# A change to a kernel

A Trainium2 kernel in raw Bass. Each change is traced through the code before it is run; then its result is given, and at the end why.

## The inputs

From the reference program:

~~~python
D_MODEL = 1024
BATCH = 1
SEQ = 256
DEPTH = 1
EPS = 1e-6
POOL_WINDOWS = (2, 4, 8, 16)
N_POOL_GROUPS = len(POOL_WINDOWS)
POOL_WIDTH = D_MODEL // 2
POOL_GC = POOL_WIDTH // N_POOL_GROUPS
HEAD_DIM = 64
N_Q_HEADS = (D_MODEL // 2) // HEAD_DIM
N_KV_HEADS = 2
GROUP = N_Q_HEADS // N_KV_HEADS
ATTN_WIDTH = N_Q_HEADS * HEAD_DIM
KV_WIDTH = N_KV_HEADS * HEAD_DIM
WINDOW = 128
BLOCK = 128
NEG_INF = -1e30
ROPE_THETA = 500000.0
ROT_DIM = HEAD_DIM // 4
N_BRANCHES = 2
GATE_WIDTH = N_BRANCHES * D_MODEL
IN_SPLITS = (POOL_WIDTH, POOL_WIDTH + ATTN_WIDTH, POOL_WIDTH + ATTN_WIDTH + KV_WIDTH,
             POOL_WIDTH + ATTN_WIDTH + 2 * KV_WIDTH)
IN_WIDTH = POOL_WIDTH + ATTN_WIDTH + 2 * KV_WIDTH + GATE_WIDTH
D_FF = 4 * D_MODEL
DEPTH_2 = 2
GRID_W = 64
CTX_LEN = 256
N_MIXERS = 3
FFN_HIDDEN = -(-8 * D_MODEL // (3 * 256)) * 256
CONV_WIDTH = 3
MLA_HEADS = D_MODEL // 64
MLA_Q_LORA = 3 * D_MODEL // 4
MLA_KV_LORA = D_MODEL // 4
MLA_NOPE = 64
MLA_ROPE = 32
def setup_inputs(seed=0):
    out = dict(first_inputs(seed))
    for name, value in second_inputs(seed + 1).items():
        if name != "x":
            out[name + "_2"] = value
    return out
def setup_inputs(seed=0):
    import zlib
    import numpy as np
    out = dict(_drawn_inputs(seed))
    spreads = {}
    factors = {'b_in': 3.151,
     'attn_sinks': 4.764,
     'ctx_2': 24.871,
     'norm_mix_g_2': 6.808,
     'norm_ffn_g_2': 64.0,
     'conv_b_2': 64.0,
     'mla_q_norm_g_2': 64.0,
     'mla_w_q_up_2': 10.459,
     'mla_kv_norm_g_2': 64.0,
     'mla_qn_nope_g_2': 64.0,
     'mla_qn_rope_g_2': 64.0,
     'mla_kn_nope_g_2': 64.0,
     'mla_kn_rope_g_2': 64.0,
     'c_ctx_2': 3.572,
     'mla_w_in_2': 2.849,
     'mla_w_kv_up_2': 2.822,
     'mla_w_out_2': 2.831}
    for name, (base, spread) in spreads.items():
        noise = np.random.default_rng([zlib.crc32(name.encode()), seed]).standard_normal(out[name].shape)
        drawn = base * np.exp(spread * noise) if base else spread * noise
        out[name] = jnp.asarray(drawn.astype(out[name].dtype))
    for name, factor in factors.items():
        out[name] = (out[name] * factor).astype(out[name].dtype)
    return out
~~~

## The kernel

This version passes the check below. Parts that the changes do not touch are left out, as marked.

~~~python
import contextlib
from collections import Counter
import concourse.bass as bass
import numpy as np
from concourse import mybir
P = 128
D = 1024
KT = D // P
SEQ = 256
NT = SEQ // P
CHUNK = 4096
COLS = 512
# ... lines 13 to 16 left out
HD = 64
# ... lines 18 to 23 left out
MH = 16
GH = 4
NOPE, ROPE, VD = 64, 32, 64
QK = NOPE + ROPE
QL, KVL = 768, 256
QKT, KVT = QL // P, KVL // P
KEYS = 2 * SEQ
SECTIONS = (
# ... lines 32 to 38 stand in the diff
X_UPDATES = 16
COL_NAMES = (("g_mix", KT), ("g_mlp", KT), ("pool_scale", 4), ("norm_mix", 2 * KT), ("norm_ffn", 2 * KT),
             ("q_norm", QKT), ("kv_norm", KVT), ("conv_k0", KT), ("conv_k1", KT), ("conv_k2", KT), ("conv_b", KT),
             ("cond", 2 * KT), ("mod_b", 64))
# ... lines 43 to 60 left out
class Count:
    def __init__(self):
        self.n, self.turn, self.per = Counter(), None, {}
    def at(self, name, back=0):
        value = self.n[name] - back
        assert value >= 0, name
        if self.turn is not None and self.per.get(name):
            assert value > 0, name
            return self.turn * self.per[name] + value
        return value
    def step(self, name, k=1):
        self.n[name] += k
        return self.at(name)
    @contextlib.contextmanager
    def loop(self, eng, turns, **per):
        start = Counter(self.n)
        with eng.Fori(0, turns) as i:
            self.turn, self.per = i, per
            yield i
        for name in set(self.n) | set(per):
            assert self.n[name] - start[name] == per.get(name, 0), (name, self.n[name] - start[name], per)
            self.n[name] = start[name] + turns * per.get(name, 0)
        self.turn, self.per = None, {}
def build(nc, a, out):
    f32, f32r = mybir.dt.float32, mybir.dt.float32r
    ACT, ALU, AX = mybir.ActivationFunctionType, mybir.AluOpType, mybir.AxisListType
    base = -(-nc.sbuf_base // 64) * 64
    def at(name, shape, offset, dtype=f32):
        return nc.alloc_sbuf_tensor_at(name, shape, dtype, offset=base + offset)
    K = 1024
# ... lines 91 to 94 left out
    ACT0 = 104 * K
# ... lines 96 to 112 left out
    stat = at("stat", [P, 160], M1 + 6 * K + 64 + 512)
    coef = at("coef", [P, 4, KT, 2], M1 + 6 * K + 64 + 512 + 640)
    PH = M1 + 6 * K + 64 + 512 + 640 + 256
# ... lines 116 to 151 left out
    ql_hi = at("ql_hi", [P, QKT, SEQ], PH + 16 * K, f32r)
    ql_lo = at("ql_lo", [P, QKT, SEQ], PH + 22 * K, f32r)
    kvl_hi = at("kvl_hi", [P, KVT, KEYS], PH + 28 * K, f32r)
    kvl_lo = at("kvl_lo", [P, KVT, KEYS], PH + 32 * K, f32r)
    q_nat = at("q_nat", [P, NT, QL], PH + 36 * K)
    kv_nat = at("kv_nat", [P, 2 * NT, KVL], PH + 42 * K)
    pe = at("pe", [P, 2 * NT, ROPE], PH + 46 * K)
    pe_t = at("pe_t", [P, 2 * NT, ROPE], PH + 46 * K + 512)
    w_pe = at("w_pe", [P, KT, ROPE], PH)
    w_pe_hi = at("w_pe_hi", [P, KT, ROPE], PH + 1 * K, f32r)
    w_pe_lo = at("w_pe_lo", [P, KT, ROPE], PH + 2 * K, f32r)
    o_nat = at("o_nat", [P, NT, D], PH)
    qg = at("qg", [P, NT, GH, QK], PH + 36 * K)
    sq = at("sq", [P, 2 * NT * GH * NOPE], PH + 39 * K)
# ... lines 166 to 171 stand in the diff
    prT = at("prT", [P, 2, 4, P], XN0 + 4 * K)
    h3_hi = at("h3_hi", [P, 2, 4, SEQ], PH + 16 * K, f32r)
    h3_lo = at("h3_lo", [P, 2, 4, SEQ], PH + 24 * K, f32r)
    silu3 = at("silu3", [P, 2, 256], PH + 32 * K)
# ... lines 176 to 186 left out
    NM, LS, ES, RD = 48, 64, 80, 96
    MX, NSINK, EPSC = 112, 120, 128
    GQ = 0
    bank = [nc.alloc_psum_tensor(f"bank{i}", [P, COLS], f32) for i in range(4)]
    turned = [nc.alloc_psum_tensor(f"turned{i}", [P, COLS], f32) for i in range(2)]
    mod_ps = nc.alloc_psum_tensor("mod_ps", [P, COLS], f32)
    small = nc.alloc_psum_tensor("small", [P, COLS], f32)
    S = nc.alloc_semaphore
    loaded = [S("loaded0"), S("loaded1")]
    hi_ready = S("hi_ready")
    lo_ready = S("lo_ready")
    lo_ready_pool = S("lo_ready_pool")
# ... lines 199 to 207 left out
    gemm_done = S("gemm_done")
    gemm_read = S("gemm_read")
    tr_done = S("tr_done")
    tr_read = S("tr_read")
# ... lines 212 to 230 left out
    negmax_ready = S("negmax_ready")
    probs_ready = S("probs_ready")
    scores_done = S("scores_done")
    pv_done = S("pv_done")
# ... lines 235 to 244 left out
    wpe_lo = S("wpe_lo")
    pe_root = S("pe_root")
    pe_sum = S("pe_sum")
    sq_ready = S("sq_ready")
# ... lines 249 to 256 stand in the diff
            n = Count()
            def load(section, k, width):
                c = n.step("chunk")
                slot = (n.n["chunk"] - 1) % 2
                if n.n["chunk"] > 2:
                    sp.wait_ge(lo_ready, 2 * n.at("chunk", 2))
                    sp.wait_ge(lo_ready_pool, 2 * n.at("chunk", 2))
                src = a[section][k] if isinstance(k, int) else a[section][bass.ds(k, 1)].rearrange("o p n -> (o p) n")
                sp.dma_start(raw[:, slot, 0:width], src).then_inc(loaded[slot], 16)
            for t in range(NT):
                sp.dma_start(x[:, t, :], a["x"][t * P:(t + 1) * P, :]).then_inc(x_loaded[t], 16)
            sp.dma_start(tab[:, :], a["tab"]).then_inc(const_loaded, 16)
            sp.dma_start(cols[:, :], a["cols"]).then_inc(const_loaded, 16)
# ... lines 270 to 275 stand in the diff
                turns = (chunks - first) // 2
                if turns:
                    with n.loop(sp, turns, chunk=2) as i:
                        load(section, i * 2 + first, width)
                        load(section, i * 2 + first + 1, width)
                if (chunks - first) % 2:
                    load(section, chunks - 1, width)
            for t in range(NT):
                sp.wait_ge(x_ready, X_UPDATES)
                sp.dma_start(out[t * P:(t + 1) * P, :], x[:, t, :]).then_inc(out_done, 16)
            sp.wait_ge(out_done, 16 * NT)
# ... lines 287 to 305 stand in the diff
            def chunk():
                n.step("chunk")
                split_half(1)
                return (n.n["chunk"] - 1) % 2
# ... lines 310 to 312 left out
            def weights(s, j0, j1):
                return w_hi[:, s, j0:j1], w_lo[:, s, j0:j1]
            rot = {"first": 0, "banks": 4}
            def rotation(banks):
                if n.n["unit"]:
                    te.wait_ge(gemm_read, n.at("unit"))
                rot["first"], rot["banks"] = n.n["unit"], banks
            def unit():
                n.step("unit")
                if n.n["unit"] > rot["banks"]:
                    te.wait_ge(gemm_read, n.at("unit", rot["banks"]))
                return bank[(n.n["unit"] - 1 - rot["first"]) % rot["banks"]]
            def product(dst, terms, second=None, also=None, before_last=None):
                for j, ((sh, sl), (mh, ml)) in enumerate(terms):
                    if before_last and j == len(terms) - 1:
                        before_last()
                    if j == second:
                        split_half(0)
                        if also:
                            also()
                    te.matmul(dst, sh, mh, start=(j == 0), stop=False)
                    te.matmul(dst, sh, ml, start=False, stop=False)
                    last = te.matmul(dst, sl, mh, start=False, stop=(j == len(terms) - 1))
                return last
# ... lines 337 to 339 left out
            def turn(pieces):
                n.step("tr")
                if n.n["tr"] > 2:
                    te.wait_ge(tr_read, n.at("tr", 2))
                dst = turned[(n.n["tr"] - 1) % 2]
# ... lines 345 to 387 left out
            for k, width in enumerate((COLS, COLS, 256)):
                s = chunk()
                for t in range(NT):
# ... lines 391 to 393 left out
                    product(b[:, 0:width], [(act_rows(t, k), weights(s, k * width, (k + 1) * width)) for k in range(KT)],
                            second=0 if width < COLS else 4 if t == 0 else None).then_inc(gemm_done, 1)
# ... lines 396 to 596 left out
            def gate_up(apart=False):
                s = chunk()
                for f in range(2):
                    for part in range(2):
# ... lines 601 to 610 left out
                        else:
                            product(b[:, :].rearrange("p (s t) -> p s t", s=2), [(cols_of[k], moving(k)) for k in range(KT)],
                                    second=half).then_inc(gemm_done, 1)
                if apart:
                    te.wait_ge(norm_ready, n.step("norm", 4))
                    for f in range(2):
                        for part in range(2):
                            cols_of = [weights(s, k * COLS + part * 256 + f * P, k * COLS + part * 256 + (f + 1) * P) for k in range(KT)]
                            product(bank[2 * f + part][:, SEQ:2 * SEQ], [(cols_of[k], (act_hi[:, 1, k, :], act_lo[:, 1, k, :])) for k in range(KT)]
                                    ).then_inc(gemm_done, 1)
            def down0(s, kts, cb, tt):
                b = unit()
                q, t = tt // NT, slice((tt % NT) * P, (tt % NT + 1) * P)
                product(b[:, :], [((h2_hi[:, k, q, t], h2_lo[:, k, q, t]),
                                   weights(s, (kts * cb + k) * COLS, (kts * cb + k + 1) * COLS)) for k in range(kts)],
                        second=0 if cb == 1 and tt == 0 else None,
                        before_last=last_feature if cb == tt == 0 else None).then_inc(gemm_done, 1)
# ... lines 628 to 655 left out
            for t in range(NT):
                b = unit()
                product(b[:, :], [(act_rows(t, k), weights(s, k * COLS, (k + 1) * COLS)) for k in range(KT)],
                        second=4 if t == 0 else None).then_inc(gemm_done, 1)
# ... lines 660 to 663 left out
            for tt in range(2 * NT):
# ... lines 665 to 668 left out
                product(b[:, first:COLS], [(act_rows(tt, k), weights(s, k * COLS + first, (k + 1) * COLS)) for k in range(KT)],
                        second=4 if tt == 0 else None).then_inc(gemm_done, 1)
# ... lines 671 to 677 left out
            last.then_inc(gemm_done, 1)
            mod_product()
            for t in range(NT):
                te.wait_ge(xn_ready, n.step("xn"))
                turn([xn[:, t, j * P:(j + 1) * P] for j in range(4)])
                turn([xn[:, t, j * P:(j + 1) * P] for j in range(4, QKT)])
            mod_gate(1)
            mod_product()
            for q in range(2):
                te.wait_ge(xn_ready, n.step("xn", 2))
# ... lines 688 to 740 stand in the diff
                    turn([o_nat[:, t, (4 * half + j) * P:(4 * half + j + 1) * P] for j in range(4)])
            te.wait_ge(tr_read, n.at("tr"))
            rotation(4)
# ... lines 744 to 747 left out
            def gate_up1(first=False):
                s = chunk()
                for t in range(NT):
# ... lines 751 to 753 left out
                    product(b[:, :], [(act_rows(t, j), weights(s, j * COLS, (j + 1) * COLS)) for j in range(KT)],
                            second=4 if t == 0 else None).then_inc(gemm_done, 1)
# ... lines 756 to 759 left out
            def down1(p, kts):
                s = chunk()
                for cb in range(2):
                    for t in range(NT):
                        b = unit()
                        product(b[:, :], [((h3_hi[:, p, k, t * P:(t + 1) * P], h3_lo[:, p, k, t * P:(t + 1) * P]),
                                           weights(s, (kts * cb + k) * COLS, (kts * cb + k + 1) * COLS)) for k in range(kts)],
                                second=0 if cb == 1 and t == 0 else None).then_inc(gemm_done, 1)
            def group1(p):
# ... lines 769 to 772 left out
                te.wait_ge(tr_read, n.at("tr", 2))
# ... lines 774 to 782 left out
            te.wait_ge(tr_read, n.at("tr"))
            down1(0, 4)
            turn_hidden1(1, 0, 4)
            te.wait_ge(tr_read, n.at("tr"))
            down1(1, 2)
            assert n.n["chunk"] == STREAM, (n.n["chunk"], STREAM)
# ... lines 789 to 795 stand in the diff
                    return
                s = (c - 1) % 2
                turns = 16 * ((c + 1) // 2)
                if n.turn is not None:
                    turns = n.turn * (8 * n.per["split"]) + turns
                act.wait_ge(loaded[s], turns)
                if n.n["unit"]:
# ... lines 803 to 810 stand in the diff
                    if n.n["ss"]:
                        act.wait_ge(ss_done, n.at("ss"))
                    act.activation(junk, src, ACT.Square, accum_out=stat[:, SS + k:SS + k + 1]).then_inc(ss_done, 1)
                    n.step("ss")
                act.wait_ge(ss_done, n.at("ss"))
                for src, junk, k in sources:
                    act.activation(stat[:, RT + k:RT + k + 1], stat[:, SS + k:SS + k + 1], ACT.Sqrt,
                                   bias=stat[:, EPSC:EPSC + 1], scale=1.0 / width).then_inc(root_ready, 1)
            def rows_out(dst, src, k):
                act.wait_ge(rstd_ready, n.step("rstd"))
                act.activation(dst, src, ACT.Copy, scale=stat[:, RS + k:RS + k + 1]).then_inc(xn_ready, 1)
                n.step("xn")
            def scaled_hi(dsts):
                for dst in dsts:
                    n.step("tr")
                    n.step("scaled")
                    act.wait_ge(tr_read, n.at("tr"))
                    k = (n.n["scaled"] - 1) % 2
                    act.activation(dst, scaled[:, k, 0:int(np.prod(dst.shape[1:]))].rearrange("p (a b) -> p a b", a=dst.shape[1]),
                                   ACT.Copy).then_inc(norm_hi, 1)
            def plain_hi(dst):
# ... lines 832 to 834 left out
                width = int(np.prod(dst.shape[1:]))
                act.activation(dst, turned[k][:, 0:width].rearrange("p (a b) -> p a b", a=dst.shape[1]), ACT.Copy).then_inc(tr_hi, 1)
# ... lines 837 to 842 left out
            def mod_copy(gate_row=None):
# ... lines 844 to 849 left out
                act.activation(mod_row[0:4, :], mod_ps[0:4, :], ACT.Copy).then_inc(mod_row_ready, 1)
# ... lines 851 to 858 left out
            act.dma_start(proj[:, 1, :], a["b_in"].rearrange("(o n) -> o n", o=1).to_broadcast([P, IN_W])).then_inc(bias_loaded, 16)
# ... lines 860 to 866 left out
            act.activation(cond_w[:, :, 0:3:2], cond_s[:, :].rearrange("p (k s) -> p k s", s=2), ACT.Copy).then_inc(cond_hi, 1)
# ... lines 868 to 877 left out
            def exps(u):
# ... lines 879 to 883 left out
                for e in range(2):
                    last = act.activation(prob[:, u % 4, e, 0:nk], score[:, u % 2, e, 0:nk], ACT.Exp,
                                          bias=stat[:, NM + 2 * u + e:NM + 2 * u + e + 1],
# ... lines 887 to 1059 left out
            def silu_chunk(early=False):
                split()
                for f in range(2):
                    n.step("unit")
                    act.wait_ge(gemm_done, n.at("unit"))
# ... lines 1065 to 1072 left out
                    act.activation(h2_hi[:, k, :, :], h2[:, f, :].rearrange("p (s t) -> p s t", s=2), ACT.Copy).then_inc(h_hi, 1)
# ... lines 1074 to 1093 left out
            act.activation(w_pe_hi[:, :, :], w_pe[:, :, :], ACT.Copy).then_inc(wpe_hi, 1)
# ... lines 1095 to 1100 left out
            for t in range(NT):
                rows_out(xn[:, t, 0:QL], q_nat[:, t, :], t)
            for tt in range(2 * NT):
                rows_out(kv_nat[:, tt, :], kv_nat[:, tt, :], 4 + tt)
            act.wait_ge(pe_sum, 1)
            act.activation(stat[:, RT + 8:RT + 12], stat[:, SS + 8:SS + 12], ACT.Sqrt, bias=stat[:, EPSC:EPSC + 1],
                           scale=1.0 / ROPE).then_inc(pe_root, 1)
            split()
# ... lines 1109 to 1143 stand in the diff
                    act.activation(kgT[:, :, tt * P:(tt + 1) * P], turned[k][0:QK, :].rearrange("p (h t) -> p h t", h=GH),
                                   ACT.Copy).then_inc(tr_read, 1)
                for t in range(NT):
                    act.wait_ge(tr_done, n.step("tr"))
# ... lines 1148 to 1163 stand in the diff
            for cb in range(2):
                split()
                n.step("unit", 2)
            for t in range(NT):
# ... lines 1168 to 1170 left out
            def silu_rows(k):
                split()
                for t in range(NT):
                    act.wait_ge(gemm_done, n.step("unit"))
# ... lines 1175 to 1198 left out
            split()
        @block.vector
        def _(ve):
            n = Count()
# ... lines 1203 to 1215 stand in the diff
            rot = {"first": 0, "banks": 4}
            def rotation(banks):
                rot["first"], rot["banks"] = n.n["unit"], banks
            def unit():
                ve.wait_ge(gemm_done, n.step("unit"))
                return bank[(n.n["unit"] - 1 - rot["first"]) % rot["banks"]]
            def recips(ks):
                for k in ks:
                    ve.wait_ge(root_ready, n.step("root"))
                    ve.reciprocal(stat[:, RS + k:RS + k + 1], stat[:, RT + k:RT + k + 1]).then_inc(rstd_ready, 1)
                    n.step("rstd")
            def scaled_rows(items):
# ... lines 1228 to 1232 left out
                before = None
                for gain, shift, hi, lo in items:
# ... lines 1235 to 1238 left out
                    dst = scaled[:, k, 0:m * w].rearrange("p (a b) -> p a b", a=m)
# ... lines 1240 to 1247 left out
                    last.then_inc(tr_read, 1)
                    if before:
                        lower(*before)
                    before = (hi, lo)
                lower(*before)
            def plain_rows(hi, lo):
# ... lines 1254 to 1257 left out
                ve.tensor_tensor(lo, turned[b][:, 0:m * w].rearrange("p (a b) -> p a b", a=m), hi.bitcast(f32),
                                 ALU.subtract).then_inc(tr_read, 1)
# ... lines 1260 to 1271 left out
            def mod_read(chunk, turn=None, step=0):
                n.step("small")
                ve.wait_ge(small_done, n.step("mod_small"))
                if turn is None:
                    dst, b = mod_col[:, 4 * chunk:4 * chunk + 4, :], col("mod_b", 4 * chunk, 4)
                else:
                    dst = mod_col[:, bass.ds(turn * (4 * step) + 4 * chunk, 4), :]
                    b = cols[:, bass.ds(turn * (4 * step) + COL["mod_b"] + 4 * chunk, 4)]
                ve.tensor_tensor(dst, small[:, 0:8].rearrange("p (k s) -> p k s", s=2),
                                 b.rearrange("p (a o) -> p a o", o=1).to_broadcast([P, 4, 2]), ALU.add).then_inc(small_read, 1)
# ... lines 1282 to 1338 left out
            ve.tensor_copy(kT[:, :, :], turned[(n.n["tr"] - 1) % 2][0:HD, :].rearrange("p (j t) -> p j t", j=KVH)).then_inc(tr_read, 1)
# ... lines 1340 to 1364 left out
                    ve.tensor_copy(pT[:, u % 2, 0:m, :], turned[(n.n["tr"] - 1) % 2][:, 0:m * P].rearrange("p (a b) -> p a b", a=m)
                                   ).then_inc(tr_read, 1)
# ... lines 1367 to 1567 left out
            def hidden_chunk(early=False):
                split()
                for f in range(2):
# ... lines 1571 to 1573 left out
                    ve.tensor_tensor(h2[:, f, :], silu[:, f, :], b[:, :], ALU.mult).then_inc(gemm_read, 2)
# ... lines 1575 to 1615 left out
            ve.tensor_copy(pe[:, :, :].rearrange("p t d -> p (t d)"), b[:, 0:2 * NT * ROPE]).then_inc(gemm_read, 1)
            ve.wait_ge(gemm_read, n.at("unit"))
            chained(ve.tensor_tensor(pe_t[:, :, :], pe[:, :, :], pe[:, :, :], ALU.mult))
            ve.tensor_reduce(stat[:, SS + 8:SS + 12], pe_t[:, :, :], AX.X, ALU.add).then_inc(pe_sum, 1)
# ... lines 1620 to 1627 left out
            def rotate(src, tmp, t, heads):
                def tabs(name):
                    return table(name, ROPE, j=ROPE * t).rearrange("p (o d) -> p o d", o=1)
                for k in range(2):
                    s = halves(tabs("sinm"), k).to_broadcast([P, heads, 2, 8])
                    last = ve.tensor_tensor(halves(tmp, k), halves(src, 1 - k), s, ALU.mult)
                chained(last)
                chained(ve.tensor_tensor(src, src, tabs("cosm").to_broadcast([P, heads, ROPE]), ALU.mult))
                return ve.tensor_tensor(src, src, tmp, ALU.add)
            for t in range(NT):
                chained(rotate(pe[:, t:t + 1, :], pe_t[:, t:t + 1, :], t, 1))
            split()
            scaled_rows([item for t in range(NT) for item in (
# ... lines 1641 to 1711 stand in the diff
            rotation(4)
            coefs(3, "norm_ffn", 1, 56)
            for cb in range(2):
                split()
# ... lines 1716 to 1721 left out
            def hidden_rows(k):
                split()
                for t in range(NT):
                    b = unit()
                    ve.wait_ge(silu_ready, n.step("silu"))
                    ve.tensor_tensor(h3[:, k, t, :], silu3[:, t, :], b[:, 256:COLS], ALU.mult).then_inc(gemm_read, 1)
# ... lines 1728 to 1753 left out
def _rows_first(w, kts):
    return w.reshape(kts, P, w.shape[1]).transpose(1, 0, 2).reshape(P, -1)
def _blocks(w):
    return [_rows_first(w[:, c:c + COLS], KT) for c in range(0, w.shape[1], COLS)]
# ... lines 1758 to 1788 left out
def kernel(**inputs):
# ... lines 1790 to 1792 left out
    def columns(vec):
# ... lines 1794 to 1798 left out
    mod_gates = [[_rows_first(mod_w[l][:, k * D + h * COLS:k * D + (h + 1) * COLS], KT) for h in range(2)] for l, k in gates]
# ... lines 1800 to 1807 left out
    for l in range(2):
# ... lines 1809 to 1814 left out
                seq += [gu[2 * i]] + ([mod_cols[12 + i]] if i < 4 else []) + [gu[2 * i + 1], dn[i]]
            else:
                seq += [gu[2 * i], gu[2 * i + 1]] + ([dn[i - 1]] if i else [])
# ... lines 1818 to 1832 stand in the diff
    for name, n, width in SECTIONS:
        arrays[name] = np.stack(stream[name])
        assert arrays[name].shape == (n, P, width), (name, arrays[name].shape)
    arrays["x"] = v["x"][0]
    arrays["ctx"] = v["ctx_2"][0]
    arrays["cols"] = np.concatenate(
        [columns(v[k]) for k in ("g_mix_pre", "g_mlp_pre", "pool_scale", "norm_mix_g_2", "norm_ffn_g_2", "mla_q_norm_g_2", "mla_kv_norm_g_2")]
# ... lines 1840 to 1862 left out
~~~

## The check

Each version is built for the chip and then run in the instruction-level simulator with its race detector on. The run must end, and the outputs must be finite and agree with the reference within bounds. A version can fail by a data race, a semaphore race, a deadlock, NaN or inf, wrong values, a read of memory that it has not written, or a refusal by the build. The simulator fills memory that was never written with NaN and refuses most reads of bytes that still belong to an earlier tile. The race detector takes semaphore waits and drains, with what follows from them, as order. Queue order serves between TensorE's matmuls and transposes, except in the row-tile case below; on another engine it does not order a compute instruction's write after an earlier compute instruction's read, whatever the distance. It also counts as data races, when nothing orders them, two engines on one PSUM bank and 32-partition quadrant, reads included; two matmuls from different row tiles of one tiling mode into one bank and quadrant; and two Pool instructions in which different Q7 cores both read or both write the same 16 partitions, the cores being counted from each operand's start partition. A wait on an engine's compute instruction covers its earlier compute instructions. Most reads of SBUF or PSUM bytes last written under another tensor's name are refused, padding included.

## Change 1, to the kernel above

~~~diff
--- before.py
+++ after.py
@@ -32,7 +32,7 @@
     ("w_in", 2, 4096), ("w_kv", 1, 2048), ("w_gates", 4, 4096), ("w_branch", 4, 4096), ("w_out", 2, 4096), ("mod_scale", 2, 4096),
     ("mlp", 24, 4096), ("mod_gate0", 2, 4096), ("conv_in", 8, 3072), ("conv_out", 2, 4096),
     ("mod_gate1", 2, 4096), ("ffn0", 20, 4096), ("ffn0_half", 1, 2048),
-    ("mod_gate2", 2, 4096), ("mla_in", 2, 4096), ("mod_gate3", 2, 4096), ("mla_up", 4, 3328), ("mla_out", 2, 4096),
+    ("mod_gate2", 2, 4096), ("mla_in", 2, 4096), ("mod_gate3", 2, 4096), ("mla_q", 4, 2304), ("mla_kv", 4, 1024), ("mla_out", 2, 4096),
     ("ffn1", 16, 4096), ("ffn1_half", 1, 2048),
 )
 STREAM = sum(n for _, n, _ in SECTIONS)
@@ -166,6 +166,7 @@
     qr_t = at("qr_t", [P, NT, GH, ROPE], PH + 43 * K)
     kg = at("kg", [P, 2 * NT, GH, QK], ACT0)
     vg = at("vg", [P, 2 * NT, GH, VD], ACT0 + 6 * K)
+    v_next = at("v_next", [P, 2 * NT, GH, VD], ACT0 + 22 * K)
     qgT = at("qgT", [QK, GH, SEQ], ACT0 + 10 * K)
     kgT = at("kgT", [QK, GH, KEYS], ACT0 + 14 * K)
     pr = at("pr", [P, 2, KEYS], XN0)
@@ -249,8 +250,11 @@
     gsum_ready = S("gsum_ready")
     groot_ready = S("groot_ready")
     qk_ready = S("qk_ready")
-    HALF = CHUNK // 2
-    SHARE = 1408
+    v_ready = S("v_ready")
+    WQ, WKV = QKT * GH * QK, KVT * COLS
+    def halves_of(width):
+        half = width // 2
+        return [(h * half, h * half + half * 11 // 16, (h + 1) * half) for h in range(2)]
     with nc.Block() as block:
         @block.sync
         def _(sp):
@@ -270,6 +274,13 @@
             sp.dma_start(rows[:, :], a["rows"].rearrange("(o n) -> o n", o=1).to_broadcast([P, NROW])).then_inc(const_loaded, 16)
             for section, chunks, width in SECTIONS:
                 first = 0
+                if section == "mla_kv":
+                    continue
+                if section == "mla_q":
+                    with n.loop(sp, chunks, chunk=2) as i:
+                        load("mla_q", i, WQ)
+                        load("mla_kv", i, WKV)
+                    continue
                 while first < chunks and (chunks < 8 or n.n["chunk"] < 2):
                     load(section, first, width)
                     first += 1
@@ -287,19 +298,29 @@
         @block.gpsimd
         def _(pool):
             n = Count()
-            def split():
+            def split(width=CHUNK):
                 n.step("chunk")
                 s = (n.n["chunk"] - 1) % 2
-                for half in range(2):
-                    part = slice(half * HALF + SHARE, (half + 1) * HALF)
+                for _, share, end in halves_of(width):
+                    part = slice(share, end)
                     pool.wait_ge(hi_ready, n.step("half"))
                     pool.tensor_tensor(w_lo[:, s, part], raw[:, s, part], w_hi[:, s, part].bitcast(f32),
                                        ALU.subtract).then_inc(lo_ready_pool, 1)
-            with n.loop(pool, STREAM // 2, chunk=2, half=4):
-                split()
-                split()
-            if STREAM % 2:
-                split()
+            def splits(chunks):
+                with n.loop(pool, chunks // 2, chunk=2, half=4):
+                    split()
+                    split()
+                if chunks % 2:
+                    split()
+            names = [name for name, _, _ in SECTIONS]
+            before = sum(c for _, c, _ in SECTIONS[:names.index("mla_q")])
+            groups = MH // GH
+            assert before % 2 == 0
+            splits(before)
+            with n.loop(pool, groups, chunk=2, half=4):
+                split(WQ)
+                split(WKV)
+            splits(STREAM - before - 2 * groups)
         @block.tensor
         def _(te):
             n = Count()
@@ -688,53 +709,64 @@
                 turn([kv_nat[:, 2 * q + t, k * P:(k + 1) * P] for k in range(KVT) for t in range(NT)])
             mod_gate(1)
             te.wait_ge(norm_ready, n.step("norm", 6))
-            def heads_group():
-                rotation(4)
-                s = chunk()
-                for t in range(NT):
-                    b = unit()
-                    product(b[:, 0:GH * QK], [((ql_hi[:, k, t * P:(t + 1) * P], ql_lo[:, k, t * P:(t + 1) * P]),
-                                               weights(s, k * GH * QK, (k + 1) * GH * QK)) for k in range(QKT)],
-                            second=5 if t == 0 else None).then_inc(gemm_done, 1)
+            te.wait_ge(gemm_read, n.at("unit"))
+            held = {}
+            def project(j):
+                if j in (0, NT):
+                    held["slot"] = chunk()
+                s = held["slot"]
+                n.step("unit")
+                te.wait_ge(gemm_read, n.at("unit", 2))
+                b = bank[2 + j % 2]
+                if j < NT:
+                    t = slice(j * P, (j + 1) * P)
+                    last = product(b[:, 0:GH * QK], [((ql_hi[:, k, t], ql_lo[:, k, t]), weights(s, k * GH * QK, (k + 1) * GH * QK))
+                                                     for k in range(QKT)], second=3 if j == 0 else None)
+                else:
+                    t = slice((j - NT) * P, (j - NT + 1) * P)
+                    last = product(b[:, :], [((kvl_hi[:, k, t], kvl_lo[:, k, t]), weights(s, k * COLS, (k + 1) * COLS))
+                                             for k in range(KVT)], second=1 if j == NT else None)
+                last.then_inc(gemm_done, 1)
+            def mla_scores(u):
+                t, h = u // GH, u % GH
+                te.matmul(bank[u % 2][:, :], qgT[:, h, t * P:(t + 1) * P], kgT[:, h, :], start=True, stop=True).then_inc(scores_done, 1)
+            def mla_values(u, tr):
+                h = u % GH
+                te.wait_ge(tr_read, tr)
+                for j in range(4):
+                    last = te.matmul(small[:, u * VD:(u + 1) * VD], prT[:, u % 2, j, :], vg[:, j, h, :], start=(j == 0), stop=(j == 3))
+                last.then_inc(pv_done, 1)
+            def attend_group(following=True):
                 for tt in range(2 * NT):
-                    b = unit()
-                    product(b[:, :], [((kvl_hi[:, k, tt * P:(tt + 1) * P], kvl_lo[:, k, tt * P:(tt + 1) * P]),
-                                       weights(s, QKT * GH * QK + k * COLS, QKT * GH * QK + (k + 1) * COLS)) for k in range(KVT)]
-                            ).then_inc(gemm_done, 1)
-                te.wait_ge(tr_read, n.at("tr"))
-                te.wait_ge(qk_ready, n.step("qk"))
-                for tt in range(2 * NT):
+                    te.wait_ge(qk_ready, n.step("qk"))
                     turn([kg[:, tt, h, :] for h in range(GH)])
                 te.wait_ge(qk_ready, n.step("qk"))
                 for t in range(NT):
                     turn([qg[:, t, h, :] for h in range(GH)])
                 te.wait_ge(tr_read, n.at("tr"))
-                te.wait_ge(gemm_read, n.at("unit"))
-                def mla_scores(u):
-                    t, h = u // GH, u % GH
-                    te.matmul(bank[u % 4][:, :], qgT[:, h, t * P:(t + 1) * P], kgT[:, h, :], start=True, stop=True).then_inc(scores_done, 1)
-                def mla_values(u, tr):
-                    h = u % GH
-                    te.wait_ge(tr_read, tr)
-                    for j in range(4):
-                        last = te.matmul(small[:, u * VD:(u + 1) * VD], prT[:, u % 2, j, :], vg[:, j, h, :], start=(j == 0), stop=(j == 3))
-                    last.then_inc(pv_done, 1)
                 small_bank()
-                for u in range(3):
+                for u in range(2):
                     mla_scores(u)
                 trs = []
                 for u in range(8):
+                    if following and u < 6:
+                        project(u)
                     te.wait_ge(probs_ready, 8 + n.step("probs"))
                     turn([pr[:, u % 2, j * P:(j + 1) * P] for j in range(4)])
                     trs.append(n.at("tr"))
-                    if u + 3 < 8:
-                        mla_scores(u + 3)
+                    if u + 2 < 8:
+                        mla_scores(u + 2)
+                    if u == 1:
+                        te.wait_ge(v_ready, n.step("v"))
                     if u:
                         mla_values(u - 1, trs[u - 1])
                 mla_values(7, trs[7])
-            with n.loop(te, 2, chunk=2, unit=12, tr=28, small=2, probs=16, qk=4):
-                heads_group()
-                heads_group()
+            for j in range(6):
+                project(j)
+            with n.loop(te, 2, chunk=2, unit=6, tr=14, small=1, probs=8, qk=5, v=1):
+                attend_group()
+            attend_group()
+            attend_group(following=False)
             te.wait_ge(small_read, n.at("small"))
             for half in range(2):
                 for t in range(NT):
@@ -789,7 +821,7 @@
         @block.scalar
         def _(act):
             n = Count()
-            def split():
+            def split(width=CHUNK):
                 n.step("split")
                 c = n.n["split"]
                 if c > STREAM:
@@ -803,8 +835,8 @@
                     act.wait_ge(gemm_done, n.at("unit"))
                 if n.n["mod"]:
                     act.wait_ge(mod_done, n.at("mod"))
-                for half in range(2):
-                    part = slice(half * HALF, (half + 1) * HALF)
+                for first, _, end in halves_of(width):
+                    part = slice(first, end)
                     act.activation(w_hi[:, s, part], raw[:, s, part], ACT.Copy).then_inc(hi_ready, 1)
             def roots(sources, width):
                 for src, junk, k in sources:
@@ -1109,35 +1141,36 @@
             mod_copy(6)
             scaled_hi([dst for t in range(NT) for dst in (ql_hi[:, 0:4, t * P:(t + 1) * P], ql_hi[:, 4:6, t * P:(t + 1) * P])])
             n.step("small")
-            split()
+            split(WQ)
             mod_copy(7)
             scaled_hi([kvl_hi[:, 0:2, q * SEQ:(q + 1) * SEQ] for q in range(2)])
             n.step("small")
             act.wait_ge(tr_done, n.at("tr"))
-            def heads_group():
-                split()
-                for t in range(NT):
-                    b = bank[t]
-                    act.wait_ge(gemm_done, n.step("unit"))
-                    act.activation(qg[:, t, :, :].rearrange("p h d -> p (h d)"), b[:, 0:GH * QK], ACT.Copy).then_inc(gemm_read, 1)
-                for tt in range(2 * NT):
-                    b = bank[(NT + tt) % 4]
-                    act.wait_ge(gemm_done, n.step("unit"))
+            def take(j):
+                act.wait_ge(gemm_done, n.step("unit"))
+                b = bank[2 + j % 2]
+                if j < NT:
+                    act.activation(qg[:, j, :, :].rearrange("p h d -> p (h d)"), b[:, 0:GH * QK], ACT.Copy).then_inc(gemm_read, 1)
+                else:
                     kv = b[:, :].rearrange("p (h d) -> p h d", h=GH)
-                    act.activation(kg[:, tt, :, 0:NOPE], kv[:, :, 0:NOPE], ACT.Copy)
-                    act.activation(vg[:, tt, :, :], kv[:, :, NOPE:NOPE + VD], ACT.Copy).then_inc(gemm_read, 1)
+                    act.activation(kg[:, j - NT, :, 0:NOPE], kv[:, :, 0:NOPE], ACT.Copy)
+                    act.activation(v_next[:, j - NT, :, :], kv[:, :, NOPE:NOPE + VD], ACT.Copy).then_inc(gemm_read, 1)
+            def squares(queries):
                 act.wait_ge(gemm_read, n.at("unit"))
-                act.activation(sq[:, :].rearrange("p (a d) -> p a d", d=NOPE), kg[:, :, :, 0:NOPE].rearrange("p t h d -> p (t h) d"),
-                               ACT.Square).then_inc(sq_ready, 1)
-                act.wait_ge(gsum_ready, n.step("gsum"))
-                act.activation(stat[:, GQ + 16:GQ + 32], stat[:, GQ:GQ + 16], ACT.Sqrt, bias=stat[:, EPSC:EPSC + 1],
-                               scale=1.0 / NOPE).then_inc(groot_ready, 1)
-                act.activation(sq[:, 0:NT * GH * QK], qg[:, :, :, :].rearrange("p t h d -> p (t h d)"), ACT.Square).then_inc(sq_ready, 1)
-                act.wait_ge(gsum_ready, n.step("gsum"))
-                act.activation(stat[:, GQ + 16:GQ + 24], stat[:, GQ:GQ + 8], ACT.Sqrt, bias=stat[:, EPSC:EPSC + 1],
-                               scale=1.0 / NOPE)
-                act.activation(stat[:, GQ + 24:GQ + 32], stat[:, GQ + 8:GQ + 16], ACT.Sqrt, bias=stat[:, EPSC:EPSC + 1],
+                if n.n["gsum"]:
+                    act.wait_ge(gsum_ready, n.at("gsum"))
+                if queries:
+                    act.activation(sq[:, 0:NT * GH * QK], qg[:, :, :, :].rearrange("p t h d -> p (t h d)"), ACT.Square).then_inc(sq_ready, 1)
+                else:
+                    act.activation(sq[:, :].rearrange("p (a d) -> p a d", d=NOPE), kg[:, :, :, 0:NOPE].rearrange("p t h d -> p (t h) d"),
+                                   ACT.Square).then_inc(sq_ready, 1)
+                n.step("gsum")
+            def group_roots():
+                act.wait_ge(gsum_ready, n.at("gsum"))
+                act.activation(stat[:, GQ:GQ + 24], stat[:, GQ:GQ + 24], ACT.Sqrt, bias=stat[:, EPSC:EPSC + 1], scale=1.0 / NOPE)
+                act.activation(stat[:, GQ + 24:GQ + 32], stat[:, GQ + 24:GQ + 32], ACT.Sqrt, bias=stat[:, EPSC:EPSC + 1],
                                scale=1.0 / ROPE).then_inc(groot_ready, 1)
+            def attend_group(following=True, width=WQ):
                 for tt in range(2 * NT):
                     act.wait_ge(tr_done, n.step("tr"))
                     k = (n.n["tr"] - 1) % 2
@@ -1148,16 +1181,47 @@
                     k = (n.n["tr"] - 1) % 2
                     act.activation(qgT[:, :, t * P:(t + 1) * P], turned[k][0:QK, :].rearrange("p (h t) -> p h t", h=GH),
                                    ACT.Copy).then_inc(tr_read, 1)
+                if following:
+                    split(WKV)
                 for u in range(8):
                     act.wait_ge(negmax_ready, 8 + n.step("negmax"))
                     if u >= 2:
                         act.wait_ge(tr_done, n.at("tr", 1))
-                    act.activation(pr[:, u % 2, :], bank[u % 4][:, :], ACT.Exp, bias=stat[:, NM + u:NM + u + 1], scale=QK ** -0.5,
+                    act.activation(pr[:, u % 2, :], bank[u % 2][:, :], ACT.Exp, bias=stat[:, NM + u:NM + u + 1], scale=QK ** -0.5,
                                    accum_out=stat[:, LS + u:LS + u + 1]).then_inc(probs_ready, 1)
                     n.step("tr")
-            with n.loop(act, 2, split=2, unit=12, tr=28, gsum=4, negmax=16):
-                heads_group()
-                heads_group()
+                    if u == 0:
+                        act.wait_ge(pv_done, n.at("pv"))
+                        n.step("pv", 8)
+                        act.activation(vg[:, :, :, :].rearrange("p a h d -> p (a h d)"), v_next[:, :, :, :].rearrange("p a h d -> p (a h d)"),
+                                       ACT.Copy).then_inc(v_ready, 1)
+                        n.step("v")
+                    if following and u < 6:
+                        if u == NT:
+                            act.wait_ge(v_ready, n.at("v"))
+                        take(u)
+                        if u == 1:
+                            squares(True)
+                        if u == 3:
+                            split(width)
+                        if u == 5:
+                            squares(False)
+                if following:
+                    group_roots()
+            split(WKV)
+            take(0)
+            take(1)
+            squares(True)
+            split(WQ)
+            for j in range(NT, 6):
+                take(j)
+            squares(False)
+            group_roots()
+            n.step("pv", 8)
+            with n.loop(act, 2, split=2, unit=6, tr=14, gsum=2, negmax=8, pv=8, v=1):
+                attend_group()
+            attend_group(width=CHUNK)
+            attend_group(following=False)
             for half in range(2):
                 for t in range(NT):
                     plain_hi(act_dst(act_hi, 0, half, t))
@@ -1203,13 +1267,13 @@
             def chained(ins):
                 ins.then_inc(dve_chain, 1)
                 ve.wait_ge(dve_chain, n.step("chain"))
-            def split():
+            def split(width=CHUNK):
                 n.step("split")
                 if n.n["split"] > STREAM:
                     return
                 s = (n.n["split"] - 1) % 2
-                for half in range(2):
-                    part = slice(half * HALF, half * HALF + SHARE)
+                for half, (first, share, _) in enumerate(halves_of(width)):
+                    part = slice(first, share)
                     ve.wait_ge(hi_ready, 2 * n.at("split") - 1 + half)
                     ve.tensor_tensor(w_lo[:, s, part], raw[:, s, part], w_hi[:, s, part].bitcast(f32),
                                      ALU.subtract).then_inc(lo_ready, 1)
@@ -1641,71 +1705,101 @@
                 (gain_cols("q_norm", 0, 4), None, ql_hi[:, 0:4, t * P:(t + 1) * P], ql_lo[:, 0:4, t * P:(t + 1) * P]),
                 (gain_cols("q_norm", 4, 2), None, ql_hi[:, 4:6, t * P:(t + 1) * P], ql_lo[:, 4:6, t * P:(t + 1) * P]))])
             gate_read(0, (1,))
-            split()
+            split(WQ)
             scaled_rows([(gain_cols("kv_norm", 0, 2), None, kvl_hi[:, 0:2, q * SEQ:(q + 1) * SEQ], kvl_lo[:, 0:2, q * SEQ:(q + 1) * SEQ])
                          for q in range(2)])
             gate_read(1, (1,))
             for tt in range(2 * NT):
                 last = ve.tensor_copy(kg[:, tt, :, NOPE:QK], pe[:, tt:tt + 1, :].to_broadcast([P, GH, ROPE]))
             chained(last)
-            def heads_group(i, g):
-                split()
-                n.step("unit", 6)
-                KH = 2 * NT * GH
-                ve.wait_ge(sq_ready, n.step("sq"))
-                ve.tensor_reduce(stat[:, GQ:GQ + KH], sq[:, :].rearrange("p (a d) -> p a d", d=NOPE), AX.X, ALU.add).then_inc(gsum_ready, 1)
-                ve.wait_ge(groot_ready, n.step("groot"))
-                chained(ve.reciprocal(stat[:, GQ + 32:GQ + 32 + KH], stat[:, GQ + 16:GQ + 16 + KH]))
-                kn = kg[:, :, :, 0:NOPE].rearrange("p t h d -> p (t h) d")
-                ve.tensor_tensor(kn, kn, stat[:, GQ + 32:GQ + 32 + KH].rearrange("p (a o) -> p a o", o=1).to_broadcast([P, KH, NOPE]),
-                                 ALU.mult).then_inc(qk_ready, 1)
-                QH = NT * GH
-                qf = qg[:, :, :, :].rearrange("p t h d -> p (t h) d")
+            QH, KH = NT * GH, 2 * NT * GH
+            qf = qg[:, :, :, :].rearrange("p t h d -> p (t h) d")
+            def of_heads(first, heads):
+                return stat[:, GQ + first:GQ + first + heads].rearrange("p (a o) -> p a o", o=1)
+            def query_sums():
                 sf = sq[:, 0:QH * QK].rearrange("p (a d) -> p a d", d=QK)
                 ve.wait_ge(sq_ready, n.step("sq"))
                 ve.tensor_reduce(stat[:, GQ:GQ + QH], sf[:, :, 0:NOPE], AX.X, ALU.add)
-                ve.tensor_reduce(stat[:, GQ + QH:GQ + 2 * QH], sf[:, :, NOPE:QK], AX.X, ALU.add).then_inc(gsum_ready, 1)
-                ve.wait_ge(groot_ready, n.step("groot"))
-                chained(ve.reciprocal(stat[:, GQ + 32:GQ + 32 + 2 * QH], stat[:, GQ + 16:GQ + 16 + 2 * QH]))
-                for first, c0, c1 in ((0, 0, NOPE), (QH, NOPE, QK)):
-                    r = stat[:, GQ + 32 + first:GQ + 32 + first + QH].rearrange("p (a o) -> p a o", o=1)
-                    last = ve.tensor_tensor(qf[:, :, c0:c1], qf[:, :, c0:c1], r.to_broadcast([P, QH, c1 - c0]), ALU.mult)
-                chained(last)
+                ve.tensor_reduce(stat[:, GQ + QH + KH:GQ + 2 * QH + KH], sf[:, :, NOPE:QK], AX.X, ALU.add).then_inc(gsum_ready, 1)
+            def query_gains():
                 ve.tensor_tensor(qf[:, :, 0:NOPE], qf[:, :, 0:NOPE],
                                  row("kn_nope", NOPE).rearrange("p (o d) -> p o d", o=1).to_broadcast([P, QH, NOPE]), ALU.mult)
                 chained(ve.tensor_tensor(qf[:, :, NOPE:QK], qf[:, :, NOPE:QK],
                                          row("qn_rope", ROPE).rearrange("p (o d) -> p o d", o=1).to_broadcast([P, QH, ROPE]), ALU.mult))
+            def query_rotation():
                 for t in range(NT):
                     last = rotate(qg[:, t, :, NOPE:QK], qr_t[:, t, :, :], t, GH)
-                last.then_inc(qk_ready, 1)
+                chained(last)
+            def key_sums():
+                ve.wait_ge(sq_ready, n.step("sq"))
+                ve.tensor_reduce(stat[:, GQ + QH:GQ + QH + KH], sq[:, :].rearrange("p (a d) -> p a d", d=NOPE), AX.X,
+                                 ALU.add).then_inc(gsum_ready, 1)
+            def normalise():
+                ve.wait_ge(groot_ready, n.step("groot"))
+                every = stat[:, GQ:GQ + 2 * QH + KH]
+                chained(ve.reciprocal(every, every))
+                for tt in range(2 * NT):
+                    k = kg[:, tt, :, 0:NOPE]
+                    ve.tensor_tensor(k, k, of_heads(QH + GH * tt, GH).to_broadcast([P, GH, NOPE]), ALU.mult).then_inc(qk_ready, 1)
+                q = qf[:, :, 0:NOPE]
+                ve.tensor_tensor(q, q, of_heads(0, QH).to_broadcast([P, QH, NOPE]), ALU.mult)
+                q = qf[:, :, NOPE:QK]
+                ve.tensor_tensor(q, q, of_heads(QH + KH, QH).to_broadcast([P, QH, ROPE]), ALU.mult).then_inc(qk_ready, 1)
+            def mla_max(u):
+                ve.wait_ge(scores_done, n.step("scores"))
+                chained(ve.tensor_reduce(stat[:, MX + u:MX + u + 1], bank[u % 2][:, :], AX.X, ALU.max))
+                ve.tensor_scalar(stat[:, NM + u:NM + u + 1], stat[:, MX + u:MX + u + 1], -QK ** -0.5, None, ALU.mult).then_inc(negmax_ready, 1)
+            def attend_group(columns, following=True, width=WQ):
                 n.step("tr", 6)
-                def mla_max(u):
-                    ve.wait_ge(scores_done, n.step("scores"))
-                    chained(ve.tensor_reduce(stat[:, MX + u:MX + u + 1], bank[u % 4][:, :], AX.X, ALU.max))
-                    ve.tensor_scalar(stat[:, NM + u:NM + u + 1], stat[:, MX + u:MX + u + 1], -QK ** -0.5, None, ALU.mult).then_inc(negmax_ready, 1)
                 for u in range(2):
                     mla_max(u)
+                if following:
+                    split(WKV)
+                    n.step("unit", 6)
                 for u in range(8):
-                    if u + 2 < 8:
-                        mla_max(u + 2)
                     ve.wait_ge(tr_done, n.step("tr"))
                     n.step("pv")
                     if u >= 2:
                         ve.wait_ge(pv_done, 8 + n.at("pv", 2))
                     ve.tensor_copy(prT[:, u % 2, :, :], turned[(n.n["tr"] - 1) % 2][:, :].rearrange("p (a b) -> p a b", a=4)).then_inc(tr_read, 1)
+                    if u + 2 < 8:
+                        mla_max(u + 2)
+                    if following:
+                        if u == 2:
+                            query_sums()
+                        if u == 3:
+                            query_gains()
+                        if u == 4:
+                            split(width)
+                        if u == 5:
+                            query_rotation()
+                        if u == 6:
+                            key_sums()
+                if following:
+                    normalise()
                 rd = stat[:, RD:RD + 8]
                 ve.wait_ge(probs_ready, 8 + n.step("probs", 8))
                 chained(ve.reciprocal(rd, stat[:, LS:LS + 8]))
                 ve.wait_ge(pv_done, 8 + n.at("pv"))
                 n.step("small")
                 for t in range(NT):
-                    dst = o_nat[:, t, bass.ds(i * (2 * GH * VD) + g * GH * VD, GH * VD)].rearrange("p (h d) -> p h d", d=VD)
+                    dst = o_nat[:, t, columns].rearrange("p (h d) -> p h d", d=VD)
                     last = ve.tensor_tensor(dst, small[:, t * GH * VD:(t + 1) * GH * VD].rearrange("p (h d) -> p h d", d=VD),
                                             rd[:, t * GH:(t + 1) * GH].rearrange("p (h o) -> p h o", o=1).to_broadcast([P, GH, VD]), ALU.mult)
                 last.then_inc(small_read, 1)
-            with n.loop(ve, 2, split=2, unit=12, tr=28, scores=16, small=2, sq=4, groot=4, probs=16, pv=16, chain=2 * 17) as i:
-                heads_group(i, 0)
-                heads_group(i, 1)
+            split(WKV)
+            n.step("unit", 6)
+            query_sums()
+            query_gains()
+            query_rotation()
+            split(WQ)
+            key_sums()
+            normalise()
+            GV = GH * VD
+            with n.loop(ve, 2, split=2, unit=6, tr=14, scores=8, small=1, sq=2, groot=1, probs=8, pv=8, chain=16) as i:
+                attend_group(bass.ds(i * GV, GV))
+            attend_group(slice(2 * GV, 3 * GV), width=CHUNK)
+            attend_group(slice(3 * GV, 4 * GV), following=False)
             for half in range(2):
                 for t in range(NT):
                     plain_rows(act_dst(act_hi, 0, half, t), act_dst(act_lo, 0, half, t))
@@ -1818,15 +1912,14 @@
         ffn.append((seq + [gu[10]] + ([dn[4]] if l else []), [dn[5]]))
     mla_in = v["mla_w_in_2"][0]
     q_up, kv_up = v["mla_w_q_up_2"][0], v["mla_w_kv_up_2"][0]
-    mla_up = [np.concatenate([_rows_first(q_up[:, g * GH * QK:(g + 1) * GH * QK], QKT), _rows_first(kv_up[:, g * COLS:(g + 1) * COLS], KVT)], axis=1)
-              for g in range(MH // GH)]
     stream = {
         "w_in": _blocks(w_in[:, 0:K0]), "w_kv": [_rows_first(w_in[:, K0:G0], KT)],
         "w_gates": _blocks(w_in[:, G0:]), "w_branch": [_down(v["w_branch_pool"][0]), mod_cols[0], _down(v["w_branch_attn"][0]), mod_cols[1]],
         "w_out": _blocks(v["w_out"][0]), "mod_scale": mod_cols[2:4], "mlp": mlp, "mod_gate0": mod_gates[0],
         "conv_in": [_rows_first(conv[:, :, f, :].reshape(D, 3 * P), KT) for f in range(KT)], "conv_out": _blocks(v["conv_w_out_2"][0]),
         "mod_gate1": mod_gates[1], "ffn0": ffn[0][0], "ffn0_half": ffn[0][1], "mod_gate2": mod_gates[2],
-        "mla_in": _blocks(mla_in[:, 0:QL + KVL]), "mod_gate3": mod_gates[3], "mla_up": mla_up, "mla_out": _blocks(v["mla_w_out_2"][0]),
+        "mla_in": _blocks(mla_in[:, 0:QL + KVL]), "mod_gate3": mod_gates[3], "mla_q": [_rows_first(q_up[:, g * GH * QK:(g + 1) * GH * QK], QKT) for g in range(MH // GH)],
+        "mla_kv": [_rows_first(kv_up[:, g * COLS:(g + 1) * COLS], KVT) for g in range(MH // GH)], "mla_out": _blocks(v["mla_w_out_2"][0]),
         "ffn1": ffn[1][0], "ffn1_half": ffn[1][1],
     }
     arrays = {}
~~~

### Trace

1. Hunks in order.
 - SECTIONS: `mla_up` 4×3328 becomes `mla_q` 4×2304 and `mla_kv` 4×1024.
 - New `v_next` at ACT0+22K, semaphore `v_ready`, and `halves_of` in place of HALF/SHARE.
 - Sync: a loop loads q and kv alternately into `raw`.
 - Pool: loops split into before, groups, after.
 - TensorE: `project` on banks 2 and 3, scores on banks 0 and 1, `v_ready` wait, loop of 2 plus two peeled groups.
 - ScalarE: `take`, `squares`, `group_roots`, the vg copy, pv waits.
 - VectorE: width in `split`, sums/gains/rotation/normalise separated, stat columns GQ..GQ+31 in place.
 - Host: arrays for the new sections.

2. Do stream counts and slots agree? Chunks before `mla_q`: 15 through `mod_scale`, 39, 41, 49, 51, 53, 73, 74, 76, 78, 80. So `before` is 80, even, and q sits in slot 0, kv in slot 1. STREAM is 80+8+2+16+1=107. Pool runs 80, then 4×2, then 19 (nine turns and one single). ScalarE runs `split(WQ)`, `split(WKV)`, `split(WQ)`, then two loop turns of KV and Q, then KV and CHUNK: 9 splits, which are q0 kv0 q1 kv1 q2 kv2 q3 kv3 and `mla_out` 0. VectorE has the same order. TensorE takes chunks at j=0 and j=2, 8 in all. The counts agree.

3. Do halves match `second`? WQ halves are 1152 = 3×384, and `second=3`. WKV halves are 512 = one k, and `second=1`. Shares are 792 and 352; for 4096 the share is 1408 as before. Host rows give 6×384=2304 and 2×512=1024. The body of `split_half` is left out; its call pattern is unchanged.

4. Can a split overwrite weights still in use? `split(width)` at u==3 follows `take(3)`; its `act.wait_ge(gemm_done, n.at("unit"))` covers projects 0 and 1, readers of slot 0. `split(WKV)` at a group's start comes after all four takes of the former kv. VectorE and Pool follow `hi_ready`. Sync waits for both lo semaphores two chunks back before reloading `raw`. The loaded count grows by `n.turn * 16`, one load per slot per turn. Closed.

5. Is a PSUM bank shared at once? `project` waits for `n.at("unit", 2)`, so bank 2+j%2 has been read by `take(j-2)`. The new wait for all of `gemm_read` precedes the first one. `mla_scores(u+2)` follows the `probs_ready` wait for u; that exp itself followed max(u) through `negmax_ready`. Across groups, all eight probs are awaited before scores 0. After the loops, `rotation(4)` waits for all units; each engine has counted 24. Closed.

6. Does vg change under a reader? The copy waits `pv_done` at `n.at("pv")`: 8 in group 0, then 16, 24, 32. VectorE's `8 +` offset shows that eight increments precede this phase. Group g needs 8+8g, all values of the earlier groups. TensorE waits `v_ready` 1, 2, 3, 4 before `mla_values(0)`. Inside the loop `at` gives turn*8+8 and the step is 8, as declared.

7. v_next itself: 4 KiB at 22K to 26K; kgT spans 14K to 22K, so there is no overlap. `take(2)` overwrites it only after `act.wait_ge(v_ready, n.at("v"))`. The copy reads bytes that ScalarE wrote; does anything order that on one queue? `squares(False)` waits `gemm_read` up to the last take, a completion wait. Bytes there belonged to earlier act data, whose matmul readers are covered by `gemm_done`; later `plain_rows` waits for later turns, after `v_ready`. The act tensor declarations are left out.

8. qg, kg and sq. `take(0)` overwrites qg after the qgT copies waited `tr_done`; VectorE's normalise came before those turns through `qk_ready`. The earlier ScalarE read in `squares(True)` is covered by the gsum wait in `squares(False)`. kg is overwritten at u≥2, after its turns and after `group_roots` awaited gsum. `squares` awaits gsum before rewriting sq, so each sum is read first. The rope part of kg is written once from `pe` and never by `take`.

9. Columns. Query nope sums go to 0..7, key sums to 8..23, query rope sums to 24..31; roots and reciprocal are in place, with `of_heads(0)`, `of_heads(8+4tt)` and `of_heads(24)`. Keys take heads in t,h order, 4 per tt. Do gains and rotation before the norm change values? The squares are taken before both, and the later multiplier is one number per head and part, so it commutes. NM begins at 48.

10. VectorE read-then-write of stat: normalise's multiplies read 0..31 and the next `query_sums` and `key_sums` write them. Normalise increments `qk_ready`; TensorE waits for it, then scores, which VectorE awaits. Same path for rd, through `small_read`. Chain count per group: 8 max, 1 gains, 5 rotation, 1 reciprocal, 1 rd = 16, as declared. kg and q multiplies touch disjoint bytes.

11. Is there a cycle? Group 0, u=0: scores 0 and 1, project 0 (q1 split beforehand), exp 0, copy, `take(0)`. At u=2, project 2 needs kv1 lo; ScalarE splits it before the exps, VectorE after max 0 and 1. VectorE at u=2 waits `sq_ready`, issued at ScalarE's u=1 after `take(1)`. At u=4 it waits for `hi_ready` from ScalarE's u=3, which needs only project 3 and a load already allowed. At u=6 it waits for the square after `take(5)`; project 5 needs `take(3)`. Normalise waits for roots after exp 7, whose max came at u=5. Values 7 needs `tr_read` already issued. The last group has no projects, splits, sums or normalise. No cycle appears.

12. tr: 6+8=14 per group, even, so the `turned` parity holds per turn. The removed `tr_read` wait before the first kg turn: could ScalarE's increments stand in for VectorE's? The first turn now waits `qk_ready`, a VectorE increment after its earlier reads of `turned`, and the Trainium skill on PSUM ties engine-attached updates to completion. Between groups, `mla_values(7)` awaits the last read. Closed.

13. Forecast: no fault was found. The riskiest new access is the vg copy over the earlier group's values, closed by `act.wait_ge(pv_done, n.at("pv"))`. Remaining doubt lies in left-out lines (`small_bank`, `split_half`, the address map). The version should pass.

Verdict before the run: it passes the check (chance of passing: 84 in 100).

### Result

The version passed the check.

## Why change 1 passed

A near version failed with a data race:

~~~text
RaceCondition: Single-core race (core 0)
WRITE(w_lo_51) without proper synchronization with prior op WRITE(w_lo_51) which is DVE instruction #759, but this WRITE is only synchronized with DVE instructions through #755.
Prior Instruction I-9116 : DVE TensorTensor wait:S[hi_ready]>=161 out=[dt.float32r@w_lo_51_set:[[8192, 128], [1, 1408]]] in=[dt.float32@raw_49_set:[[8192, 128], [1, 1408]], dt.float32@w_hi_50_set:[[8192, 128], [1, 1408]]] op=AluOpType.subtract  update:S[lo_ready]++1
[cut]
~~~

From that version to this one:

~~~diff
--- before.py
+++ after.py
@@ -1142,5 +1142,5 @@
             scaled_hi([dst for t in range(NT) for dst in (ql_hi[:, 0:4, t * P:(t + 1) * P], ql_hi[:, 4:6, t * P:(t + 1) * P])])
             n.step("small")
-            split()
+            split(WQ)
             mod_copy(7)
             scaled_hi([kvl_hi[:, 0:2, q * SEQ:(q + 1) * SEQ] for q in range(2)])
@@ -1706,5 +1706,5 @@
                 (gain_cols("q_norm", 4, 2), None, ql_hi[:, 4:6, t * P:(t + 1) * P], ql_lo[:, 4:6, t * P:(t + 1) * P]))])
             gate_read(0, (1,))
-            split()
+            split(WQ)
             scaled_rows([(gain_cols("kv_norm", 0, 2), None, kvl_hi[:, 0:2, q * SEQ:(q + 1) * SEQ], kvl_lo[:, 0:2, q * SEQ:(q + 1) * SEQ])
                          for q in range(2)])
~~~

The easiest place to break is the shared write of `w_lo`: three engines must cut each chunk at the same columns. Here ScalarE's and VectorE's first query chunk is the 81st, and both call `split(WQ)`, as Pool does in `split(WQ)` / `split(WKV)`. From `halves_of(2304)` the halves start at 0 and 1152. VectorE writes 0–792 and 1152–1944, Pool 792–1152 and 1944–2304: disjoint. No semaphore orders the two writers; both wait only for `hi_ready`, so the disjoint columns are the protection.

The near version left plain `split()` in both engines' calls just before the kv rows, with Pool at WQ. The message's prior instruction waits `hi_ready>=161`, which is 2·81−1, and writes 1408 columns, the CHUNK share. Pool's 792–1152 lies inside 0–1408, and in the second half 1944–2304 meets VectorE's 2048–3456. The second writer is cut from the message; likely it is Pool's subtract. The rule, from the check and the message: two engines' writes to the same bytes need an order by semaphore.

Both writers would subtract the same operands in the overlap, so the race alone need not change a value. But in the near version neither engine writes `w_lo` columns 1408–1944, which lie inside the 2304 that TensorE reads, so an earlier chunk's low parts would stay there; the effect on the outputs was not run. Other new hazards, such as `vg` reuse and banks 2 and 3, have their own waits.

On a chip. No chip run of this version is shown, and a pass in the simulator leaves that open.

The trace in hindsight. The forecast was right. Steps 2 and 3 decided it: they list the splits as q0 kv0 q1 kv1 q2 kv2 q3 kv3 `mla_out`, and the shares 792 and 352. Neither says that VectorE and Pool write `w_lo` with no order between them, so disjoint columns are the only guard; step 13 put the main risk at the `vg` copy instead. Steps 3, 7 and 13 rested in part on left-out lines: `split_half`, the act tensors and `small_bank`; step 6 inferred the earlier eight `pv_done` increments from VectorE's offset. The pass settles, for the simulator, the open doubts about those and the address map.

To carry over. When a change makes chunk widths vary and two engines share the split of one buffer, check at every call, those before the new loops included, that both use the same width, since waiting on the same producer does not order the two writers.
